# A change to a kernel

A Trainium2 kernel in raw Bass. Each change is traced through the code before it is run; then its result is given, and at the end why.

## The inputs

From the reference program:

~~~python
D_MODEL = 1024
BATCH = 1
SEQ = 256
DEPTH = 2
GRID_W = 64
HEAD_DIM = 64
A_Q_HEADS = 8
A_KV_HEADS = 2
A_GROUP = A_Q_HEADS // A_KV_HEADS
B_HEADS = 4
B_V_DIM = 2 * HEAD_DIM
A_WIDTH = A_Q_HEADS * HEAD_DIM
B_WIDTH = B_HEADS * B_V_DIM
A_Q_COLS = A_Q_HEADS * HEAD_DIM
A_KV_COLS = A_KV_HEADS * HEAD_DIM
B_QK_COLS = 2 * B_HEADS * HEAD_DIM
B_V_COLS = B_HEADS * B_V_DIM
IN_COLS = A_Q_COLS + 2 * A_KV_COLS + 2 * B_QK_COLS + B_V_COLS
N_BRANCH = 2
D_FF = 2816
Q_BLOCK = 128
ROPE_THETA = 10000.0
ROPE_AXIS_DIM = HEAD_DIM // 2
N_ADA = 9
EPS = 1e-6
CTX_LEN = 256
MIX_HALF = D_MODEL // 2
RET_HEADS = 4
RET_DV = MIX_HALF // RET_HEADS
RET_DK = RET_DV // 2
RET_DECAY_BASE = 5
GLA_HEADS = 4
GLA_DV = MIX_HALF // GLA_HEADS
GLA_DK = GLA_DV // 2
GLA_GATE_RANK = 16
GLA_GATE_TAU = 16.0
SCAN_CHUNK = 64
RET_QK = RET_HEADS * RET_DK
RET_V = RET_HEADS * RET_DV
GLA_QK = GLA_HEADS * GLA_DK
GLA_V = GLA_HEADS * GLA_DV
ATT_HEAD_DIM = 64
ATT_Q_HEADS = D_MODEL // ATT_HEAD_DIM
def setup_inputs(seed=0):
    out = dict(first_inputs(seed))
    for name, value in second_inputs(seed + 1).items():
        if name != "x":
            out[name + "_2"] = value
    return out
def setup_inputs(seed=0):
    import zlib
    import numpy as np
    out = dict(_drawn_inputs(seed))
    spreads = {}
    factors = {'ada_b': 4.479,
     'norm_g': 7.278,
     'qk_g': 8.0,
     'lam_p': 8.0,
     'subln_g': 8.0,
     'b_gate': 24.742,
     'final_g': 2.777,
     'ev_gla_gk_b_2': 8.0,
     'ev_gla_norm_g_2': 91.068,
     'od_sink_2': 34.157,
     'ev_ret_theta_2': 6.468}
    for name, (base, spread) in spreads.items():
        noise = np.random.default_rng([zlib.crc32(name.encode()), seed]).standard_normal(out[name].shape)
        drawn = base * np.exp(spread * noise) if base else spread * noise
        out[name] = __import__('jax').numpy.asarray(drawn.astype(out[name].dtype))
    for name, factor in factors.items():
        out[name] = (out[name] * factor).astype(out[name].dtype)
    return out
~~~

## The kernel

This version passes the check below. Parts that the changes do not touch are left out, as marked.

~~~python
from contextlib import ExitStack
import numpy as np
import concourse.bass as bass
from concourse import mybir
F32 = mybir.dt.float32
F32R = mybir.dt.float32r
ALU = mybir.AluOpType
ACT = mybir.ActivationFunctionType
AX_X = mybir.AxisListType.X
P = 128
T = 256
D = 1024
KB = D // P
# ... lines 14 to 24 left out
def shape_constants():
    i = np.arange(P)
    t = np.arange(T)
    ident = np.eye(P)
# ... lines 29 to 71 left out
        self.sem, self.name, self.book, self.count = sem, name, book, 0
# ... lines 73 to 80 left out
    def at(self, key):
        if self.book["known"]:
            return self.book[self.name, key]
        return 1
def program(nc, A, out_ap, book):
    ctx = ExitStack()
    with ctx:
        def sb(name, shape, dt=F32):
            return ctx.enter_context(nc.sbuf_tensor(name, shape, dt))
        def sem(name):
            return ctx.enter_context(nc.semaphore(name))
# ... lines 92 to 100 left out
        hid = sb("hid", [P, 3, 2, T])
        resx = sb("resx", [P, KB, T])
        resc = sb("resc", [P, KB, T])
        nraw = sb("nraw", [P, KB, T])
# ... lines 105 to 107 left out
        pcol = sb("pcol", [P, 512])
        cact = sb("cact", [P, 3, KB])
# ... lines 110 to 112 left out
        R = ctx.enter_context(nc.psum_tensor("R", [P, 4, 512], F32))
# ... lines 114 to 117 left out
        ident, ones = K("ident"), K("ones")
# ... lines 119 to 122 left out
        def part(at, blocks, width=T):
            return arena[:, at * 256:at * 256 + blocks * width].rearrange("p (b t) -> p b t", b=blocks)
        rows, row_at, nrow = [], {}, 0
        def add_rows(name, ap, r):
            nonlocal nrow
            row_at[name] = nrow
            done = 0
            while done < r:
                g, o = (nrow + done) // P, (nrow + done) % P
                k = min(r - done, P - o)
                rows.append((g, o, k, 0, P, ap[done:done + k, :]))
                done += k
            nrow += r
# ... lines 136 to 144 stand in the diff
                r = nrow
                for half in range(2):
                    rows.append((r // P, r % P, 1, 64 * half, 64, A["qk_g"][l, i:i + 1, :]))
                row_at["qk_g", l, i] = r
                nrow += 1
        add_rows("subln_g", A["subln_g"], 2)
        add_rows("b_gate", flat(A["b_gate"], "l d"), 32)
        add_rows("final_g", A["final_g"].rearrange("(r c) -> r c", c=P), 8)
        add_rows("gla_g", A["ev_gla_norm_g_2"], 1)
        add_rows("ada_b", flat(A["ada_b"], "l d"), 144)
        add_rows("b_mod", flat(A["b_mod_2"], "l d"), 96)
        add_rows("ln_g", flat(A["ln_g_2"], "l i d"), 32)
        add_rows("ln_b", flat(A["ln_b_2"], "l i d"), 32)
        groups = (nrow + P - 1) // P
        assert groups * P <= 512
        def pc(name, k=0, n=1):
            a = row_at[name] + k
            return pcol[:, a:a + n]
# ... lines 163 to 173 left out
        stat = ecol[:, 80:160]
        def ada(l, v):
            return (A["ada_w"], l, v, 0, row_at["ada_b"] + 72 * l + 8 * v, ("ada", l, v))
        def wmod(l, v, which):
            return (A["w_mod_2"], l, v, which, row_at["b_mod"] + 48 * l + 8 * v, ("mod", l, v, which))
        MODS = {
# ... lines 180 to 186 left out
            "evx": ([wmod(1, 0, 2), wmod(1, 1, 2)], []),
# ... lines 188 to 190 left out
        for phase in MODS:
            mod_first[phase] = m
            for v in MODS[phase][0] + MODS[phase][1]:
                mod_col[v[5]] = m
                m += 1
        NMOD = m
        def mc(key, k=0, n=1):
            a = mod_col[key] * KB + k
# ... lines 199 to 205 stand in the diff
                  ("odc", 2), ("odx", 6), ("odo", 4), ("M1", 32)]
        first, n = {}, 0
        for name, k in PHASES:
# ... lines 209 to 215 left out
        ff0 = {name: i for i, name in enumerate(("F0", "F1", "F2", "F3", "Mc", "M0", "M1"))}
# ... lines 217 to 219 left out
        mod_step = sem("mod_step")
        mod_turned = sem("mod_turned")
        mod_taken = sem("mod_taken")
# ... lines 223 to 228 stand in the diff
        out_landed = sem("out_landed")
        pe_out = signal("pe_out")
        act_out = signal("act_out")
        dve_out = signal("dve_out")
# ... lines 233 to 237 left out
        hidp = hid[:].rearrange("p s f t -> p (s f) t")
        words = lambda ap: ap.rearrange("p b t -> p (b t)")
        rstd = hid[:, 2, 1, :]
        EVEN = {
# ... lines 242 to 252 left out
            "sp": [words(part(4 + 2 * i, 2)).rearrange("p (c e) -> p c e", c=4) for i in range(2)],
# ... lines 254 to 258 left out
            "vtok": part(24, 4), "p": [part(28 + 4 * i, 2, 512) for i in range(2)],
            "pt": [part(36 + 4 * i, 4) for i in range(2)],
        }
        one_block = lambda at: part(at, 1)[:, 0, :]
        beside_even = (part(24, 8), one_block(45), one_block(46), Y[:, 2, 0:T], Y[:, 3, 0:T])
        beside_mlp = (part(0, 8), one_block(8), one_block(9), R[:, 1, 0:T], R[:, 1, T:2 * T])
        STATS = {"n6": beside_even, "lc0": beside_even, "lx0": beside_mlp, "lc1": beside_mlp,
                 "lx2": (nraw[:], one_block(8), one_block(9), R[:, 1, 0:T], R[:, 0, 0:T]),
                 "lx1": (part(24, 8), one_block(32), one_block(33), Y[:, 2, 0:T], Y[:, 3, 0:T])}
        alone = (nraw[:], rstd, hid[:, 2, 0, :], R[:, 1, 0:T], R[:, 0, 0:T])
        stats_of = lambda key: STATS.get(key, alone)
        EVEN_ORDER = (0, 1, 2, 3, 4, 5, 6, 7, 10, 11, 8, 9)
        MLP_LN = {"Mc": ("lx0", resx), "M0": ("lc1", resc)}
        EVEN_LN = {"c": ("n6", resx), "x": ("lc0", resc)}
        block = ctx.enter_context(nc.Block())
        @block.sync
        def _(sp):
            sp.wait_ge(dve_out.sem, dve_out.at("rows_clear0"))
            for g, o, k, c0, w, src in rows:
                sp.dma_start(arena[o:o + k, g * P + c0:g * P + c0 + w], src).then_inc(param_landed, 16)
            small = arena[0:1, 1024:1024 + 16 + 8 + 512]
            sp.dma_start(small[:, 0:16], A["od_sink_2"]).then_inc(param_landed, 16)
            sp.dma_start(small[:, 16:24], A["ev_ret_theta_2"].rearrange("a b c -> a (b c)")).then_inc(param_landed, 16)
            sp.dma_start(small[:, 24:536], A["lam_p"].rearrange("a b c -> (a b c)").rearrange("(a c) -> a c", a=1)).then_inc(param_landed, 16)
            def load(n, src, i=0, shape=(8, 256)):
                if n >= RING or not isinstance(i, int):
                    sp.wait_ge(lo_done, START + n - RING + 1 + 6 * i)
                dst = stage[:, n % RING, :].rearrange("p (a b) -> p a b", a=shape[0])
                sp.dma_start(dst, src).then_inc(chunk_landed[n % RING], 16)
# ... lines 288 to 292 left out
            def table_load(which, after):
                sp.wait_ge(*after)
                a = BASE_W + which * TABLE_W
                sp.dma_start(table[:], A["const"][:, a:a + TABLE_W]).then_inc(table_landed.sem, table_landed.dma(which))
            def ffn(name, l, i):
                n = first[name]
                g, u, d = A["ffn_wg"][l, i], A["ffn_wu"][l, i], A["ffn_wd"][l, i]
                load(n, cols(g, 0))
                load(n + 1, cols(u, 0))
                with sp.Fori(0, BODIES) as b:
# ... lines 303 to 307 left out
            def mlp(name, l):
                n = first[name]
                w1, w2 = A["mlp_w1_2"][l], A["mlp_w2_2"][l]
                load(n, cols(w1, 0))
                with sp.Fori(0, BODIES) as b:
# ... lines 313 to 319 left out
            def mixer(l):
                linear(f"in{l}", A["w_in"][l], 9)
                linear(f"gate{l}", A["w_gate"][l], 8)
                n = first[f"out{l}"]
                for c in range(2):
                    load(n + c, cols(A["w_ba"][l], c, 512), 0, (4, 512))
                for c in range(2):
                    load(n + 2 + c, cols(A["w_bb"][l], c, 512), 0, (4, 512))
                for c in range(4):
                    load(n + 4 + c, cols(A["w_o"][l], c))
            def even_small(which):
                sp.wait_ge(dve_out.sem, dve_out.at(("even_free", which)))
                e = EVEN
                key = lrw_landed
                sp.dma_start(e["lrw"], A["ev_w_in_2"][0].rearrange("(k p) n -> p k n", p=P)[:, :, 3072:3104]).then_inc(key.sem, key.dma((which, 0)))
                sp.dma_start(e["gkw"], A["ev_gla_gk_w_2"][0].rearrange("a r n -> r a n")).then_inc(key.sem, key.dma((which, 1)))
                sp.dma_start(e["gkb"], A["ev_gla_gk_b_2"].rearrange("a b n -> a (b n)")).then_inc(key.sem, key.dma((which, 2)))
            table_load(0, (param_landed, 0))
            ffn("F0", 0, 0)
            mixer(0)
            ffn("F1", 0, 1)
            ffn("F2", 1, 0)
            mixer(1)
            ffn("F3", 1, 1)
            table_load(1, (dve_out.sem, dve_out.at("table_free")))
            ev = A["ev_w_in_2"][0]
# ... lines 346 to 349 left out
            linear("evoc", A["ev_w_out_2"][0], 4)
            even_small("x")
            for c in range(12):
                load(first["evx"] + c, cols(ev, EVEN_ORDER[c]))
            linear("evox", A["ev_w_out_2"][0], 4)
            mlp("Mc", 0)
            mlp("M0", 0)
            linear("odc", A["od_w_qkv_2"][0], 2, 4)
            linear("odx", A["od_w_qkv_2"][0], 6)
            linear("odo", A["od_w_out_2"][0], 4)
            mlp("M1", 1)
            for a in range(2):
                sp.wait_ge(act_out.sem, act_out.at(("out", a)))
                sp.dma_start(out_ap[0, a * P:(a + 1) * P, :], words(part(4 * a, 4))).then_inc(out_landed, 16)
            sp.wait_ge(out_landed, 32)
        @block.gpsimd
        def _(pool):
            def mod_load(m, w, l, v, i=0):
                for q in range(4):
                    c = 4 * m + q
                    if c >= 2:
                        pool.wait_ge(mod_step, 2 * (c - 1) + 8 * i)
                    src = w[l].rearrange("(k p) n -> p k n", p=P)[:, 2 * q:2 * q + 2, bass.ds(v * 1024, 1024)]
                    pool.dma_start(modw[:, c % 2, :].rearrange("p (a b) -> p a b", a=2), src).then_inc(mod_landed[c % 2], 16)
            for phase, (single, loop) in MODS.items():
                m = mod_first[phase]
# ... lines 376 to 382 left out
        def _(pe):
# ... lines 384 to 419 left out
            def down_chunk(n, slot, i, opens, ends=None):
                pe.wait_ge(lo_done, START + n + 1 + 6 * i)
                for d in range(8):
# ... lines 423 to 428 left out
                    if ends in MODS and d == 5:
                        turn_mod(ends, mod_first[ends] + len(MODS[ends][0]) + len(MODS[ends][1]) - 1)
                last.then_inc(chunk_used, 1)
            def ffn(name):
# ... lines 433 to 449 left out
                with pe.Fori(0, BODIES) as b:
                    for j in range(2):
                        up_gate(1 + j, n + 2 + 3 * j, b)
                        up(1 + j, n + 3 + 3 * j, b)
                        if j == 0:
                            turn_mod(name, m, b)
# ... lines 456 to 461 left out
            def mlp(name):
# ... lines 463 to 479 left out
                with pe.Fori(0, BODIES) as b:
                    for j in range(3):
                        up(1 + j, n + 1 + 2 * j, b)
                        if j == 0 and m is not None:
                            turn_mod(name, m, b)
                        down(j, n + 2 + 2 * j, b)
                down(15, n + 31)
            def turn_mod(phase, m, i=0, banks=None):
                banks = R[:, 2:4, :] if banks is None else banks
                pe.wait_ge(mod_step, 8 * (m + 1) + 8 * i)
# ... lines 490 to 496 stand in the diff
                if key == "n6":
                    pe.wait_ge(dve_out.sem, dve_out.at((key, "res", 3)))
                if key in ("lx0", "lc1"):
                    pe.wait_ge(dve_out.sem, dve_out.at((key, "centered", 3)))
                for h in range(4):
                    pe.wait_ge(act_out.sem, act_out.at((key, "sq", h)))
                    for k in range(2 * h, 2 * h + 2):
                        last = mm(out, ones, src[:, k, :], start=k == 0, stop=k == 7, skip_group_check=True)
                last.then_inc(pe_out.sem, pe_out.next((key, "sum")))
            def mean_sums(key, src):
                if key in ("lc0", "lx1"):
                    pe.wait_ge(dve_out.sem, dve_out.at((key, "res", 3)))
                for k in range(8):
                    if k % 2 == 0:
                        pe.wait_ge(dve_out.sem, dve_out.at((key, "res", k // 2)))
                    last = mm(stats_of(key)[3], ones, src[:, k, :], start=k == 0, stop=k == 7, skip_group_check=True)
                last.then_inc(pe_out.sem, pe_out.next((key, "mean")))
            def rms_stat(key):
                column_sums(key)
                if key != "n0":
                    keep_warm(R[:, 1, :], 22)
            def ln_stat(key, res):
                mean_sums(key, res)
                column_sums(key)
                if key != "lx3":
                    keep_warm(R[:, 2, :], 36)
            def transpose(out, src, n=P):
# ... lines 524 to 530 stand in the diff
            pe.wait_ge(x_landed, 32)
            for s, (src, res) in enumerate(((arena[:, 2048:4096], resx), (nraw[:].rearrange("p b t -> p (b t)"), resc))):
                v = src.rearrange("p (a d) -> p a d", a=2)
                for k in range(KB):
                    for a in range(2):
                        last = transpose(Y[:, k // 2, (k % 2) * T + a * P:(k % 2) * T + (a + 1) * P],
                                         v[:, a, k * P:(k + 1) * P])
# ... lines 538 to 548 stand in the diff
                n = first[f"in{l}"]
                proj = part(0, 18)
                first_chunk(n, R[:, 0, :], ("in", l))
                qk_banks = ((0, 2, Y[:, 0, :]), (2, 2, Y[:, 1, :]), (4, 1, R[:, 3, 0:T]))
                for c in range(9):
# ... lines 554 to 557 left out
                    if c == 3:
                        for g, (a, w, bank) in enumerate(qk_banks):
                            pe.wait_ge(act_out.sem, act_out.at(("hsq", l, g)))
                            mm(bank, K("blk"), words(part(18, 5)[:, a:a + w, :]), start=True, stop=True) \
                                .then_inc(pe_out.sem, pe_out.next(("hsum", l, g)))
                    if c == 4:
                        turn_mod(f"in{l}", mod_first[f"in{l}"], banks=Y[:, 2:4, :])
                    if c == 5:
                        for g, (a, w, bank) in enumerate(qk_banks):
# ... lines 567 to 569 left out
                    if c == 7:
                        pe.wait_ge(dve_out.sem, dve_out.at(("roped", l, 2)))
                        for e, sel in enumerate(("sel_even", "sel_odd")):
# ... lines 573 to 575 left out
                pe.wait_ge(act_out.sem, act_out.at(("kdup", l)))
# ... lines 577 to 586 left out
                turned = nraw[:].rearrange("p b t -> p (b t)")
                pt_a = turned[:, 0:1024].rearrange("p (h k q) -> p h k q", h=2, k=2)
                pt_d = turned[:, 1024:1536].rearrange("p (k q) -> p k q", k=2)
                prob = lambda s: (part(41, 2), hid[:, 0, :, :]) if s % 2 == 0 else (hid[:, 1, :, :], hid[:, 2, :, :])
                def scores(s):
                    hp, qt = s // 2, s % 2
                    if s >= 2:
                        pe.wait_ge(act_out.sem, act_out.at(("exp", l, s - 2)))
# ... lines 595 to 633 left out
                for s in range(8):
                    scores(s)
                    if s == 0:
                        pe.wait_ge(act_out.sem, act_out.at(("vtok", l)))
# ... lines 638 to 651 left out
                for c in range(4):
# ... lines 653 to 667 left out
                    if c == 0:
                        pe.wait_ge(act_out.sem, act_out.at(("osq", l)))
# ... lines 670 to 676 left out
            def even(which):
                e = EVEN
                proj, vtok = e["proj"], e["vtok"]
                E = EVEN
# ... lines 681 to 687 left out
                for c in range(12):
# ... lines 689 to 705 left out
                    if c == 2:
                        pe.wait_ge(act_out.sem, act_out.at(("lr", which)))
# ... lines 708 to 714 left out
                if which == "x":
                    pe.wait_ge(mod_taken, mod_first["evx"] + 2)
                pe.wait_ge(drained.sem, drained.at(("ev", which, 11)))
                pe.wait_ge(act_out.sem, act_out.at(("la", which)))
# ... lines 719 to 728 left out
                def decays(u):
                    kind, blk, d = u // 4, (u // 2) % 2, u % 2
                    if kind == 1:
                        pe.wait_ge(dve_out.sem, dve_out.at(("la", which)))
                        if u >= 5:
                            pe.wait_ge(act_out.sem, act_out.at(("ee", which, u - 1)))
# ... lines 735 to 757 left out
                def states(u):
                    kind, blk, b = u // 4, (u // 2) % 2, u % 2
                    pe.wait_ge(drained.sem, drained.at(("ke", which, u)))
                    if u == 0:
                        pe.wait_ge(act_out.sem, act_out.at(("vt", which)))
# ... lines 763 to 796 left out
                def norm_sums(p):
                    pe.wait_ge(act_out.sem, act_out.at(("osq", which, p)))
# ... lines 799 to 816 left out
                pe.wait_ge(act_out.sem, act_out.at(("orstd", which, 2)))
# ... lines 818 to 820 left out
            def odd():
                O = ODD
# ... lines 823 to 835 left out
                for kt in range(4):
                    for f in range(2):
                        src = O["v"][:, f, kt * P:(kt + 1) * P]
                        last = transpose(Y[:, kt // 2, (kt % 2) * T + f * P:(kt % 2) * T + (f + 1) * P], src)
                last.then_inc(pe_out.sem, pe_out.next("odvt"))
                for g in range(5):
# ... lines 842 to 844 left out
                    src = [O["q"][:, 2 * g:2 * g + 2, :]] if g < 4 else [O["k"][:, 0, 0:T], O["k"][:, 1, 0:T]]
# ... lines 846 to 852 left out
                pe.wait_ge(act_out.sem, act_out.at("odvt"))
# ... lines 854 to 856 left out
                pe.wait_ge(act_out.sem, act_out.at("odkdup"))
                def scores(h):
                    r = 64 * (h % 2)
                    if h >= 2:
                        pe.wait_ge(act_out.sem, act_out.at(("odexp", h - 2)))
# ... lines 862 to 917 left out
            for k in range(KB):
                if k % 2 == 0:
                    pe.wait_ge(act_out.sem, act_out.at(("final", "n", k // 2)))
# ... lines 921 to 924 left out
        def _(act):
# ... lines 926 to 931 left out
            def done(ins, key):
                ins.then_inc(act_out.sem, act_out.next(key))
# ... lines 934 to 941 left out
            def gate_act(name, func, j, bank, slot, used, i=0, per=2):
# ... lines 943 to 947 left out
                f(hid[:, slot, :, :].rearrange("p f t -> p (f t)"), bank, func).then_inc(act_done, 1)
            def hidden_hi(name, j, slot, i=0, per=2):
# ... lines 950 to 954 left out
                nc.scalar.copy(hhi[:, slot, :, :], hid[:, slot, :, :]).then_inc(hidhi_done, 1)
            def ffn(name):
# ... lines 957 to 959 left out
                gate_act(name, ACT.Silu, 0, R[:, 0, :], 0, n)
                hidden_hi(name, 0, 0)
                with act.Fori(0, BODIES) as b:
                    for j in range(2):
# ... lines 964 to 966 left out
                        gate_act(name, ACT.Silu, 1 + j, R[:, 0, :], s, n + 2 + 3 * j, b)
# ... lines 968 to 990 left out
                        body(b)
                conv(n + 33)
            def squares(key, src, ready):
                nc.scalar.preload_act_table_set(LN_EXP)
                for h in range(4):
                    if key == "n0":
                        act.wait_ge(act_out.sem, act_out.at(("turned", 1)))
                    else:
                        act.wait_ge(dve_out.sem, dve_out.at(ready(h)))
                    done(f(stats_of(key)[0][:, 2 * h:2 * h + 2, :], src[:, 2 * h:2 * h + 2, :], ACT.Square), (key, "sq", h))
            def inv_root(out, src, n, eps):
                link(f(out, src, ACT.Ln, scale=1.0 / n, bias=eps))
                return f(out, out, ACT.Exp, scale=-0.5)
            def split_hi(key, blocks=KB, at=0, src=None, q=0):
                src = nraw if src is None else src
                for h in range(blocks // 2):
                    act.wait_ge(dve_out.sem, dve_out.at((key, "n", q + h)))
                    done(nc.scalar.copy(xhi[:, at + 2 * h:at + 2 * h + 2, :], src[:, 2 * h:2 * h + 2, :]), (key, "xhi", q + h))
            def root(key, eps):
                act.wait_ge(pe_out.sem, pe_out.at((key, "sum")))
                _, dst, _, _, sums = stats_of(key)
                done(inv_root(dst, sums, D, eps), (key, "rstd"))
            def shifted_hi(target, shift):
                for k in range(KB):
                    if k % 2 == 0:
                        act.wait_ge(dve_out.sem, dve_out.at((target, "n", k // 2)))
                    last = f(xhi[:, k, :], nraw[:, k, :], ACT.Identity, bias=shift(k))
                    if k % 2 == 1:
                        done(last, (target, "xhi", k // 2))
            def rms(key, target, l, i):
                if key != "n0":
                    squares(key, resx, lambda h: (key, "res", h))
                root(key, eps6)
                shifted_hi(target, lambda k: mc(("ada", l, 3 * i), k))
# ... lines 1025 to 1037 stand in the diff
            squares("n0", resx, None)
            conv(0)
            conv(1)
            act.wait_ge(dve_out.sem, dve_out.at("lamdot"))
            done(f(stat[0:1, 0:4], stat[0:1, 0:4], ACT.Exp), "lamexp")
            act.wait_ge(dve_out.sem, dve_out.at("small"))
            link(f(ec("theta"), ec("theta"), ACT.Exp))
            done(f(ec("lg_all"), ec("theta"), ACT.Ln, scale=-1.0, bias=one), "lg")
            def mixer(l):
                n = first[f"in{l}"]
                proj = part(0, 18)
                for c in range(9):
# ... lines 1050 to 1053 left out
                    if c == 2:
                        nc.scalar.preload_act_table_set(LN_EXP)
                        act.wait_ge(drained.sem, drained.at(("in", l, 2)))
                        for g, (a, w) in enumerate(((0, 2), (2, 2), (4, 1))):
                            done(f(part(18, 5)[:, a:a + w, :], proj[:, a:a + w, :], ACT.Square), ("hsq", l, g))
                    if c == 3:
                        for g, (a, w, sums) in enumerate(((0, 2, Y[:, 0, :]), (2, 2, Y[:, 1, :]), (4, 1, R[:, 3, 0:T]))):
# ... lines 1061 to 1070 left out
                prob = lambda s: (part(41, 2), hid[:, 0, :, :]) if s % 2 == 0 else (hid[:, 1, :, :], hid[:, 2, :, :])
                turned = nraw[:].rearrange("p b t -> p (b t)")
                pt_a = turned[:, 0:1024].rearrange("p (h k q) -> p (h k) q", h=2, k=2)
                pt_d = turned[:, 1024:1536].rearrange("p (k q) -> p k q", k=2)
                def exps(s):
# ... lines 1076 to 1078 left out
                    for h in range(2):
                        f(pa[:, h, :], R[:, 2 + s % 2, h * T:(h + 1) * T], ACT.Exp, scale=SCALE,
                          bias=stat[:, o + 4 + h:o + 5 + h], accum_out=stat[:, o + 8 + h:o + 9 + h])
                    for h in range(2):
                        last = f(pd[:, h, :], pd[:, h, :], ACT.Exp, scale=SCALE,
                                 bias=stat[:, o + 6 + h:o + 7 + h], accum_out=stat[:, o + 10 + h:o + 11 + h])
# ... lines 1085 to 1135 left out
            def even(which):
                E = EVEN
# ... lines 1138 to 1140 left out
                def exps(u):
# ... lines 1142 to 1144 left out
                    if kind == 0:
                        src = K("pos_f" if d == 0 else "pos_b")
                        plus, minus = ec("lg", 2 * d + blk, 1), ec("neglg", 2 * d + blk, 1)
                    else:
                        act.wait_ge(pe_out.sem, pe_out.at(("bcum", which, u)))
                        src, plus, minus = R[:, 0, 0:T], 1.0 / 16.0, -1.0 / 16.0
# ... lines 1151 to 1212 left out
            def odd():
                O = ODD
# ... lines 1215 to 1269 left out
            rms("n0", "F0", 0, 0)
# ... lines 1271 to 1292 left out
            ln("lx2", resx)
            shifted_hi("M1", lambda k: ec("shift", k, 1))
            mlp("M1")
            ln("lx3", resx)
            for k in range(KB):
                if k % 2 == 0:
                    act.wait_ge(dve_out.sem, dve_out.at(("final", "n", k // 2)))
                last = f(nraw[:, k, :], resx[:, k, :], ACT.Identity, bias=pc("ln_b", 24 + k))
# ... lines 1301 to 1306 left out
        def _(dve):
# ... lines 1308 to 1313 left out
            def done(ins, key):
                ins.then_inc(dve_out.sem, dve_out.next(key))
# ... lines 1316 to 1322 left out
                v.tensor_tensor(wlo[:, s, :], stage[:, s, :], whi[:, s, :].bitcast(F32), ALU.subtract).then_inc(lo_done, 1)
            def mod_step_op(phase, m, which, t, i=0):
                c = 4 * m + t // 2
                if t % 2 == 0:
# ... lines 1327 to 1335 stand in the diff
                    dve.wait_ge(mod_step, 8 * m + t + 8 * i)
                    v.scalar_tensor_tensor(out=acc, in0=w, scalar=cc, in1=acc, op0=ALU.mult, op1=ALU.add).then_inc(mod_step, 1)
            def mod_single(phase, q, lo, hi):
                for t in range(lo, hi):
                    mod_step_op(phase, mod_first[phase] + q, MODS[phase][0][q][3], t)
# ... lines 1341 to 1344 left out
            def take_mod(m, i=0, banks=None):
                banks = R[:, 2:4, :] if banks is None else banks
                dve.wait_ge(mod_turned, m + 1 + i)
                dst = mcol[:, 8 * m:8 * m + 8] if isinstance(i, int) else mcol[:, bass.ds(8 * i + 8 * m, 8)]
                v.tensor_reduce(dst, banks.rearrange("p a (k n) -> p (a k) n", k=4), AX_X, ALU.add).then_inc(mod_taken, 1)
            def mod_bias(phase, a=0, end=None):
                vectors = MODS[phase][0] + MODS[phase][1]
                end = len(vectors) if end is None else end
                dve.wait_ge(mod_taken, mod_first[phase] + end)
                while a < end:
# ... lines 1355 to 1357 left out
                    m, row = mod_first[phase] + a, vectors[a][4]
                    cols = mcol[:, 8 * m:8 * (m + b - a)]
                    last = v.tensor_tensor(cols, cols, pcol[:, row:row + 8 * (b - a)], ALU.add)
                    a = b
                link(last)
            def gated(name, j, bank, slot, i=0, per=2, used=0):
# ... lines 1364 to 1366 left out
                h = hid[:, slot, :, :].rearrange("p f t -> p (f t)")
                v.tensor_tensor(h, h, h if bank is None else bank, ALU.mult).then_inc(gated_done, 1)
            def hidden_lo(name, j, slot, i=0, per=2):
                dve.wait_ge(hidhi_done, pair0[name] + j + 1 + per * i)
                v.tensor_tensor(hlo[:, slot, :, :], hid[:, slot, :, :], hhi[:, slot, :, :].bitcast(F32), ALU.subtract) \
                    .then_inc(hidden_ready, 1)
            def ffn(name):
# ... lines 1374 to 1376 left out
                mod_single(name, 0, 0, 4)
# ... lines 1378 to 1380 left out
                mod_single(name, 0, 4, 8)
                with dve.Fori(0, BODIES) as b:
                    for j in range(2):
# ... lines 1384 to 1389 left out
                        if j == 0:
                            take_mod(m, b)
# ... lines 1392 to 1467 left out
            def split_lo(key, src=None, at=0, blocks=KB, q=0):
                src = nraw if src is None else src
                for h in range(blocks // 2):
                    dve.wait_ge(act_out.sem, act_out.at((key, "xhi", q + h)))
# ... lines 1472 to 1479 left out
            def take_root(key, eps):
                dve.wait_ge(act_out.sem, act_out.at((key, "rstd")))
# ... lines 1482 to 1484 left out
            def final_norm(key):
                take_root(key, 1e-6)
                for k in range(KB):
                    last = v.scalar_tensor_tensor(out=resx[:, k, :], in0=resx[:, k, :], scalar=pc("final_g", k), in1=stats_of(key)[1],
                                                  op0=ALU.mult, op1=ALU.mult)
                link(last)
            def rms(key, target, l, i):
# ... lines 1492 to 1494 left out
                normal_split(key, target, resx, lambda k: mc(("ada", l, 3 * i), k))
            def normal_split(key, target, res, shift):
                rs = stats_of(key)[1]
                def normal(q):
                    for k in (2 * q, 2 * q + 1):
                        last = v.scalar_tensor_tensor(out=nraw[:, k, :], in0=res[:, k, :], scalar=ec("scale", k, 1), in1=rs,
                                                      op0=ALU.mult, op1=ALU.mult)
                    done(last, (target, "n", q))
                def lo(q):
                    dve.wait_ge(act_out.sem, act_out.at((target, "xhi", q)))
                    for k in (2 * q, 2 * q + 1):
                        last = v.scalar_tensor_tensor(out=xlo[:, k, :], in0=nraw[:, k, :], scalar=shift(k),
# ... lines 1507 to 1549 left out
                if split:
                    split_lo(key)
                else:
                    own((key, "n", 3))
# ... lines 1554 to 1566 stand in the diff
            link(v.tensor_tensor(prod, lam[:, :, 0, :], lam[:, :, 1, :], ALU.mult))
            done(v.tensor_reduce(stat[0:1, 0:4], prod, AX_X, ALU.add), "lamdot")
            dve.wait_ge(pe_out.sem, pe_out.at("small"))
            v.tensor_copy(ec("sink"), R[:, 1, 0:16])
            done(v.tensor_copy(ec("theta"), R[:, 1, 16:24]), "small")
            dve.wait_ge(act_out.sem, act_out.at("lamexp"))
            e = stat[0:1, 0:4].rearrange("p (l a) -> p l a", a=2)
            link(v.tensor_tensor(stat[0:1, 4:6], e[:, :, 1], e[:, :, 0], ALU.subtract))
            for l in range(2):
                lam_init = 0.8 - 0.6 * float(np.exp(-0.3 * l))
                last = v.tensor_scalar(stat[0:1, 4 + l:5 + l], stat[0:1, 4 + l:5 + l], -lam_init, None, ALU.add)
# ... lines 1578 to 1581 left out
            dve.wait_ge(act_out.sem, act_out.at("lg"))
            lg = ec("lg_all").rearrange("p (a h) -> p a h", h=2)
            v.tensor_copy(ec("lg")[0:64, :], lg[0:64, :, 0])
            link(v.tensor_copy(ec("lg")[64:128, :], lg[64:128, :, 1]))
# ... lines 1586 to 1591 stand in the diff
            def ada_residual(name, key, l, i):
                link(v.tensor_scalar(ec("g2x"), mc(("ada", l, 3 * i + 2), 0, 8), 0.5, None, ALU.mult))
                ff_residual(name, key, resx, lambda k: ec("g2x", k, 1), 33)
            def mixer(l):
# ... lines 1596 to 1607 left out
                for c in range(9):
                    conv(n + c + 2)
                    if c == 4:
                        take_mod(m, banks=Y[:, 2:4, :])
                        for g, (a, w, _) in enumerate(qk_banks):
                            dve.wait_ge(act_out.sem, act_out.at(("hrstd", l, g)))
                            gain = pcol[:, row_at["qk_g", l, a // 4]:row_at["qk_g", l, a // 4] + 1]
# ... lines 1615 to 1621 left out
                    for _ in range(steps[c]):
                        mod_single(f"in{l}", t // 8, t % 8, t % 8 + 1)
                        t += 1
                prob = lambda s: (part(41, 2), hid[:, 0, :, :]) if s % 2 == 0 else (hid[:, 1, :, :], hid[:, 2, :, :])
                dist = qk_table
                def maxima(s):
# ... lines 1628 to 1632 left out
                    v.tensor_reduce(stat[:, o:o + 2], R[:, 2 + s % 2, :].rearrange("p (h k) -> p h k", h=2), AX_X, ALU.max)
# ... lines 1634 to 1638 left out
                    link(v.tensor_reduce(stat[:, o + 2:o + 4], pd, AX_X, ALU.max))
                    done(v.tensor_scalar(stat[:, o + 4:o + 8], stat[:, o:o + 4], -SCALE, None, ALU.mult), ("max", l, s))
                def normalise(s):
                    pa, pd = prob(s)
                    o = 20 * (s % 2)
                    dve.wait_ge(act_out.sem, act_out.at(("exp", l, s)))
                    link(v.reciprocal(stat[:, o + 12:o + 16], stat[:, o + 8:o + 12]))
                    link(v.tensor_scalar(stat[:, o + 15:o + 16], stat[:, o + 15:o + 16], ec("neglam", l, 1), None, ALU.mult))
                    v.tensor_scalar(pd[:, 0, :], pd[:, 0, :], stat[:, o + 14:o + 15], None, ALU.mult).then_inc(dve_chain, 1)
                    links[0] += 1
                    for h in range(2):
                        v.tensor_scalar(pa[:, h, :], pa[:, h, :], stat[:, o + 12 + h:o + 13 + h], None, ALU.mult)
                    dve.wait_ge(dve_chain, links[0])
                    done(v.scalar_tensor_tensor(out=pd[:, 0, :], in0=pd[:, 1, :], scalar=stat[:, o + 15:o + 16], in1=pd[:, 0, :],
# ... lines 1653 to 1665 left out
                for c in range(4):
                    conv(n + c + 2)
                    if c == 1:
                        dve.wait_ge(act_out.sem, act_out.at(("orstd", l)))
# ... lines 1670 to 1702 left out
            def even(which, res):
                E = EVEN
# ... lines 1705 to 1708 left out
                for c in range(12):
# ... lines 1710 to 1724 left out
                    if c == 4:
                        dve.wait_ge(act_out.sem, act_out.at(("la", which)))
# ... lines 1727 to 1732 left out
                def decays(u):
                    kind, blk, d, b = u // 4, (u // 2) % 2, u % 2, u % 2
                    q, k = proj[:, 12 * kind + blk, :], proj[:, 12 * kind + 2 + blk, :]
                    dve.wait_ge(act_out.sem, act_out.at(("ee", which, u)))
# ... lines 1737 to 1752 left out
                def scan(u):
                    d, b = u % 2, u % 2
                    sp = E["sp"][b]
# ... lines 1756 to 1771 left out
                def y_out(p):
                    kind, blk = p // 2, p % 2
                    dve.wait_ge(act_out.sem, act_out.at(("orstd", which, p)))
# ... lines 1775 to 1806 left out
            def odd():
                O = ODD
# ... lines 1809 to 1838 left out
                def normalise(h):
                    o = 20 * (h % 2)
                    dve.wait_ge(act_out.sem, act_out.at(("odexp", h)))
# ... lines 1842 to 1920 left out
~~~

## The check

Each version is built for the chip and then run in the instruction-level simulator with its race detector on. The run must end, and the outputs must be finite and agree with the reference within bounds. A version can fail by a data race, a semaphore race, a deadlock, NaN or inf, wrong values, a read of memory that it has not written, or a refusal by the build. The simulator fills memory that was never written with NaN and refuses most reads of bytes that still belong to an earlier tile.

## Change 1, to the kernel above

~~~diff
--- before.py
+++ after.py
@@ -136,9 +136,6 @@
         def flat(ap, pattern):
             return ap.rearrange(pattern + " -> (" + pattern.replace("(", "").replace(")", "") + ")") \
                      .rearrange("(r c) -> r c", c=P)
-        add_rows("c", flat(A["c"], "b d"), 8)
-        add_rows("c_2", flat(A["c_2"], "b d"), 8)
-        add_rows("c_ctx_2", A["c_ctx_2"].rearrange("(r c) -> r c", c=P), 8)
         add_rows("norm_g", flat(A["norm_g"], "l i d"), 48)
         for l in range(2):
             for i in range(2):
@@ -199,7 +196,7 @@
             return mcol[:, a:a + n]
         macc_arena = arena[:, 43 * 256:47 * 256]
         macc_even = hid[:].rearrange("p s f t -> p (s f t)")[:, 0:1024]
-        macc_of = lambda phase: macc_even if phase == "evx" else macc_arena
+        macc_of = lambda phase, m: macc_even if phase == "evx" or m == 1 else macc_arena
         PHASES = [("F0", 33), ("in0", 9), ("gate0", 8), ("out0", 8), ("F1", 33),
                   ("F2", 33), ("in1", 9), ("gate1", 8), ("out1", 8), ("F3", 33),
                   ("evc", 12), ("evoc", 4), ("evx", 12), ("evox", 4), ("Mc", 32), ("M0", 32),
@@ -223,6 +220,7 @@
         act_done, gated_done = sem("act_done"), sem("gated_done")
         hidhi_done, hidden_ready = sem("hidhi_done"), sem("hidden_ready")
         param_landed = sem("param_landed")
+        c_landed = sem("c_landed")
         table_landed = signal("table_landed")
         x_landed = sem("x_landed")
         lrw_landed = signal("lrw_landed")
@@ -490,7 +488,7 @@
                 if m > 0:
                     pe.wait_ge(mod_taken, m + i)
                 for k in range(KB):
-                    last = nc.tensor.transpose(banks[:, k // 4, (k % 4) * P:(k % 4 + 1) * P], macc_of(phase)[:, k * P:(k + 1) * P], ident)
+                    last = nc.tensor.transpose(banks[:, k // 4, (k % 4) * P:(k % 4 + 1) * P], macc_of(phase, m)[:, k * P:(k + 1) * P], ident)
                 last.then_inc(mod_turned, 1)
             def column_sums(key):
                 src, _, _, _, out = stats_of(key)
@@ -524,7 +522,7 @@
                 return nc.tensor.transpose(out, src, ident[0:n, 0:n])
             nparam = 16 * (len(rows) + 4)
             pe.wait_ge(param_landed, nparam)
-            pe.wait_ge(dve_out.sem, dve_out.at("rows_clear"))
+            pe.wait_ge(dve_out.sem, dve_out.at("rows_clear0"))
             for g in range(groups):
                 last = transpose(R[:, 0, g * P:(g + 1) * P], arena[:, g * P:(g + 1) * P])
             last.then_inc(pe_out.sem, pe_out.next("params"))
@@ -538,11 +536,11 @@
                 last.then_inc(pe_out.sem, pe_out.next(("turned", s)))
                 pe.wait_ge(act_out.sem, act_out.at(("turned", s)))
             rms_stat("n0")
-            turn_mod("start", 0)
             small = arena[0:1, 1024:1024 + 536]
             mm(R[:, 1, 0:24], ones[0:1, :], small[:, 0:24], start=True, stop=True).then_inc(pe_out.sem, pe_out.next("small"))
             pe.wait_ge(dve_out.sem, dve_out.at("lam"))
             mm(R[:, 1, 0:2], ones[0:1, :], stat[0:1, 4:6], start=True, stop=True).then_inc(pe_out.sem, pe_out.next("lam"))
+            turn_mod("start", 0)
             turn_mod("start", 1)
             keep_warm(R[:, 1, :], 24)
             def mixer(l):
@@ -1025,13 +1023,16 @@
             def ln(key, res):
                 squares(key, res, lambda h: (key, "centered", h))
                 root(key, eps5)
+            for a, src in enumerate((A["c"].rearrange("b (k p) -> p (b k)", p=P), A["c_2"].rearrange("b (k p) -> p (b k)", p=P),
+                                     A["c_ctx_2"].rearrange("(k p) -> p k", p=P))):
+                act.dma_start(cact[:, a, :], src, allow_slow_non_contiguous=True).then_inc(c_landed, 16)
             act.dma_start(base[:], A["const"][:, 0:BASE_W]).then_inc(param_landed, 16)
             act.dma_start(arena[:, 2048:4096].rearrange("p (a d) -> p a d", a=2),
                           A["x"].rearrange("b (a p) d -> p (b a) d", p=P)).then_inc(x_landed, 16)
             act.dma_start(nraw[:].rearrange("p b t -> p (b t)").rearrange("p (a d) -> p a d", a=2),
                           A["ctx_2"].rearrange("b (a p) d -> p (b a) d", p=P)).then_inc(x_landed, 16)
-            act.wait_ge(dve_out.sem, dve_out.at("pcol"))
-            done(f(cact[:].rearrange("p a k -> p (a k)"), pcol[:, 0:24], ACT.Silu), "cact")
+            act.wait_ge(c_landed, 48)
+            done(f(cact[:], cact[:], ACT.Silu), "cact")
             for s, res in enumerate((resx, resc)):
                 act.wait_ge(pe_out.sem, pe_out.at(("turned", s)))
                 done(nc.scalar.copy(res[:].rearrange("p b t -> p (b t)").rearrange("p (b t) -> p b t", b=4), Y[:]), ("turned", s))
@@ -1327,9 +1328,9 @@
                     dve.wait_ge(mod_landed[c % 2], 16 * (c // 2 + 1) + 32 * i)
                 w = modw[:, c % 2, (t % 2) * 1024:(t % 2) * 1024 + 1024]
                 cc = cact[:, which, t:t + 1]
-                acc = macc_of(phase)
+                acc = macc_of(phase, m)
                 if t == 0:
-                    if m > 0:
+                    if m > 1:
                         dve.wait_ge(mod_turned, m + i)
                     v.tensor_scalar(acc, w, cc, None, ALU.mult).then_inc(mod_step, 1)
                 else:
@@ -1554,13 +1555,10 @@
             for i, count in enumerate((lo_done, gated_done, hidden_ready, act_done)):
                 v.memset(stat[:, 72 + i:73 + i], 0.0).then_inc(count, START)
             done(v.memset(arena[:, (groups - 1) * P:groups * P], 0.0), "rows_clear0")
-            dve.wait_ge(param_landed, 16 * (len(rows) + 4))
-            done(v.memset(stat[:, 79:80], 0.0), "rows_clear")
+            dve.wait_ge(act_out.sem, act_out.at("cact"))
+            mod_single("start", 0, 0, 8)
             dve.wait_ge(pe_out.sem, pe_out.at("params"))
             done(v.tensor_copy(pcol[:], R[:, 0, :]), "pcol")
-            dve.wait_ge(act_out.sem, act_out.at("cact"))
-            mod_single("start", 0, 0, 8)
-            take_mod(0)
             small = arena[0:1, 1024:1024 + 536]
             lam = small[:, 24:536].rearrange("p (x a n) -> p x a n", x=4, a=2)
             prod = arena[0:1, 1600:1600 + 256].rearrange("p (x n) -> p x n", x=4)
@@ -1586,6 +1584,7 @@
             v.tensor_scalar(pc("b_gate", 0, 32), pc("b_gate", 0, 32), 0.5, None, ALU.mult)
             done(v.tensor_scalar(ec("neglg"), ec("lg"), -1.0, None, ALU.mult), "neglg")
             mod_single("start", 1, 0, 8)
+            take_mod(0)
             conv(0)
             take_mod(1)
             mod_bias("start")
~~~

### Trace

1. The hunks, in order.
 - Rows: `c`, `c_2` and `c_ctx_2` (24 rows) leave `rows`; every `row_at`, `nrow` and `len(rows)` shifts.
 - `macc_of(phase, m)`: vector m == 1 accumulates in `hid` words 0:1024 instead of `arena` 11008:12032.
 - New semaphore `c_landed`.
 - PE `turn_mod`: the same `macc_of` argument; banks R[:, 2:4].
 - PE params: the wait on `rows_clear` becomes `rows_clear0`.
 - PE start: `turn_mod("start", 0)` moves behind the `small` and `lam` matmuls (bank R1).
 - ACT: three DMAs into `cact`; the wait on `pcol` becomes `c_landed` 48; Silu runs in place.
 - DVE `mod_step_op`: the `mod_turned` wait applies only from m > 1.
 - DVE start: the `param_landed` wait and `rows_clear` go; `mod_single("start", 0, 0, 8)` now precedes the `params` wait and the `pcol` copy.
 - DVE: `take_mod(0)` moves behind `mod_single("start", 1, 0, 8)`.

2. Row count. What remains is 48 + 4 + 2 + 32 + 8 + 1 + 144 + 96 + 32 + 32 = 399 rows; before it was 423. `groups` = (399 + 127) // 128 = 4 in both. Rows 384 to 398 fill partitions 0 to 14 of group 3, and `v.memset(arena[:, (groups - 1) * P:groups * P], 0.0)` clears the rest before SP loads, because SP waits for `rows_clear0`. `nparam = 16 * (len(rows) + 4)` counts the rows, three small loads and `base`, so it still matches. The c DMAs use another semaphore and do not fill it. Closed.

3. The c loads. `"b (k p) -> p (b k)"` puts c[128k + p] at partition p, column k, which is what the transposed rows gave. Shapes are [128, 8] on both sides, b is 1, and each DMA gives 1024 short descriptors, far under the per-engine limit. Three increments of 16 make 48, and the wait is for the full 48, so the Trainium skill's DMA page, which says only the full increments mean landed data, is satisfied. `allow_slow_non_contiguous=True` is an argument no other printed line uses; nothing printed contradicts it. Silu in place reads and writes the same elements. `cact` is only read afterwards by DVE, behind `dve_out`-side wait `act_out.at("cact")`.

4. Does m == 1 in `hid` collide? `macc_even` is words 0:1024; `rstd` is `hid[:, 2, 1, :]`, words 1280:1536. ACT's `root("n0")` writes words 1280:1536 only. F0's first write of hid slot 0 depends on F0 matmuls, which PE issues after `turn_mod("start", 1)`; the Trainium skill says matmuls complete in program order. For m = 2, `mod_turned` >= 2 is awaited before arena is overwritten, which covers m = 0 as well. Closed.

5. Turn counts. `mod_single("start", 0)` raises `mod_step` to 8; `mod_single("start", 1)` raises it to 16 without needing `mod_turned`. PE turns m = 0 at `mod_step` 8 after waiting for `lam`; DVE signals `lam` before `take_mod(0)`. DVE then waits `mod_turned` 1, raises `mod_taken` to 1, and PE's turn of m = 1 waits for that. `take_mod(1)` waits for 2. No cycle appears here, and R2/R3 are not overwritten before the read. DVE's read of `small` in arena now relies on `pe_out.at("params")`, which PE signals after `param_landed` reached `nparam`; that is transitive and enough.

6. Now the removed ACT wait. It used to be `act.wait_ge(dve_out.sem, dve_out.at("pcol"))`. What else hung on it? PE transposes parameters into all of bank R0: `transpose(R[:, 0, g * P:(g + 1) * P], ...)` for g = 0..3, then signals `params`. DVE reads the bank: `done(v.tensor_copy(pcol[:], R[:, 0, :]), "pcol")`.
 The next PE writer of R0 is `rms_stat("n0")`. `stats_of("n0")` falls to `alone`, whose fifth entry is `R[:, 0, 0:T]`; `column_sums` unpacks `src, _, _, _, out`, so its matmuls write R0 columns 0:256, the first with `start` true.

7. What orders that write after the `pcol` copy? PE's path after `params`: `pe.wait_ge(x_landed, 32)`, transposes into Y, `act_out.at(("turned", 0))`, the same for 1, and then in `column_sums` the wait `act_out.at((key, "sq", h))`. The special waits on `dve_out` there are for `n6`, `lx0` and `lc1`, not `n0`. On ACT, `squares("n0", ...)` takes the branch `act.wait_ge(act_out.sem, act_out.at(("turned", 1)))`; no `dve_out` wait.
 Before the change, the chain was DVE `pcol`, ACT `cact`, ACT `turned`, ACT `sq`, PE sums: ordered. Now ACT waits only for `c_landed` 48 and for PE, so nothing in PE's path comes from DVE past `rows_clear0`.

8. Could DVE's side close it from the other end? DVE runs: wait `cact`, eight steps of `mod_single` waiting for `mod_landed` chunks 0 to 3 (1 MiB each, from Pool), wait `params`, copy. None of these is awaited by PE before the sums; the first PE wait with a DVE source is `turn_mod` or `dve_out.at("lam")`, both after `rms_stat("n0")`. And DVE waits for nothing after `params` before its copy. So the copy from R0 and the sums into R0 are unordered both ways.
 On a plausible schedule the weighted accumulation over 4 MiB of weights delays the copy while PE needs only x and ctx (2 MiB), so `pcol` columns 0:256 may even receive the sums. Even if the copy goes first, no semaphore says so. The Trainium skill's PSUM page calls a TensorE write beside a VectorE access of one bank and quadrant a collision.

9. Remaining places. `turn_mod("start", 0)` after `lam` uses R2/R3 while `lam` uses R1, no overlap. `keep_warm(R[:, 1, :], 24)` follows the turn of m = 1, hence `mod_step` 16, which DVE reaches after it signals `neglg`; the hidden lines between hold the `lam` copy, but do not decide the finding. Later ACT readers of `pcol` sit behind later `dve_out` counts such as `lamdot`.

10. Weighing. Row arithmetic, c layout, `hid` reuse and turn counts hold. The dropped `pcol` wait was the only printed edge protecting bank R0 between DVE's copy and PE's n0 sums. The detector meets this pair at the start of the program on every schedule; wrong parameters would be a later consequence. The forecast is a data race on PSUM R0.

Verdict before the run: it fails with a data race (chance of passing: 4 in 100).

### Result

The version failed with a data race.

~~~text
PsumBankConflict: PSUM bank conflict (core 0): DVE READ(R) and the earlier PE WRITE(R) both use PSUM bank 0, partitions 0-31, and nothing orders them: the earlier instruction is PE instruction #40 and engine DVE is only synchronized with PE instructions through #4.
Prior Instruction I-1131 :  PE Matmult out=[dt.float32@R_set:[[2048, 128], [1, 256]]] in=[dt.float32@nraw_set+768:[[2048, 128], [1, 256]], dt.float32@base_set+128:[[1672, 128], [1, 128]]] start_tensor_calc=False stop_tensor_calc=False tile_size=(128, 128) tile_position=(0, 0) 
Current Instruction I-13276 : DVE TensorCopy wait:S[pe_out]>=1 out=[dt.float32@pcol_set:[[512, 128], [1, 512]]] in=[dt.float32@R_set:[[2048, 128], [1, 512]]]  update:S[dve_out]++1
~~~

## Trying a fix

Steps 6 to 8 found this fault. The copy `pcol[:], R[:, 0, :]` is I-13276, and PE #40, I-1131, is the n0 sum reading `nraw` and `ones`. DVE waited only for `pe_out` 1, PE through #4. As long as both use bank R0, a repair has to order copy before sums; a PE wait does so while the early `mod_single` stays.

~~~diff
--- before.py
+++ after.py
@@ -536,4 +536,5 @@
                 last.then_inc(pe_out.sem, pe_out.next(("turned", s)))
                 pe.wait_ge(act_out.sem, act_out.at(("turned", s)))
+            pe.wait_ge(dve_out.sem, dve_out.at("pcol"))
             rms_stat("n0")
             small = arena[0:1, 1024:1024 + 536]
~~~

PE now starts the n0 sums only after DVE has signalled `pcol`, so all reads of bank R0 are over. DVE's way there needs `cact`, the Pool chunks and `params`; none needs a later PE instruction, so no cycle arises. The new wait adds no increment and no space. The residual risk is a second race hidden behind the first, in the `hid` accumulator or the moved turns; steps 4 and 5 hold by reading, so passing is likely. Chance of passing: 86 in 100.

The patched version passed the check.

The run confirms that the added wait closes the race and that the moved turns and the accumulator in `hid` raise no second fault; the patched version was not run on a chip. It cures the fault. It gives up the overlap of the n0 sums with the eight `mod_single` steps that stand before the `pcol` copy. Copying `pcol` ahead of those steps, with the wait kept, is another place to mend.

## Why change 1 failed

The rule that decides the case is that two engines may not access one PSUM bank and quadrant without an order between them; it stands in the message and on the Trainium skill's PSUM page. Before the change, `act.wait_ge(dve_out.sem, dve_out.at("pcol"))` protected these lines.

The fault is real on a chip too (not run): an overlap raises `PSUM_COLLISION` by that page, and a late copy takes sums into `pcol` columns 0:256.

The trace in hindsight. The forecast was right, and steps 6 to 8 decided it. Step 8 is false in "PE needs only x and ctx (2 MiB)": PE also waits `param_landed` for `nparam`, and through ACT for `c_landed` 48. Step 8 is also false in "the first PE wait with a DVE source": PE waits for `rows_clear0` before the parameter transposes, as step 7 allows; that signal precedes the copy and orders nothing here. Step 3 is false in "`dve_out`-side wait": the wait is on `act_out`. The other numbers recount: 399 rows, 4 groups, 1024 descriptors, words 1280:1536, `mod_step` 8 and 16, 1 MiB chunks. Steps 5 and 9 lean on left-out lines for the `lam` signal and copy. The first result settles that a sum reached bank 0 before the copy in that run; the pass of the patched version bears out steps 2 to 5, which found no other fault.

To carry over. When a change drops a wait because its data now arrives another way, list what else that wait ordered, here the read that empties a PSUM bank before the next engine writes it.
